# Restructuring the RMS sums of squares, the sample-column q/k scale broadcast, and the placement of adaLN weight and key-cache loads

A Trainium2 kernel in Tile, reviewed for correctness before it was run.

## The reference

~~~python
import functools
import jax, jax.numpy as jnp
from jax import lax
import numpy as np
D_MODEL = 1024
BATCH = 1
SEQ = 512
DEPTH = 1
DEC_BATCH = 8
DEC_SEQ = 1
PAST_LEN = 1024
PAGE_SIZE = 128
HEAD_DIM = 128
N_ATT_GROUPS = 3
HEADS_PER_GROUP = 4
WINDOWS = (128, 512, 2048)
DILATIONS = (1, 4, 16)
N_STEPS = 128
N_ATT_HEADS = N_ATT_GROUPS * HEADS_PER_GROUP
ATT_QKV = N_ATT_HEADS * HEAD_DIM
ATT_OUT = HEADS_PER_GROUP * HEAD_DIM
CHUNK = 128
SGU_WIDTH = 512
SGU_GROUPS = 8
SGU_GROUP_DIM = SGU_WIDTH // SGU_GROUPS
D_FF = -(-8 * D_MODEL // (3 * 256)) * 256
SPLITS = (ATT_QKV, 2 * ATT_QKV, 3 * ATT_QKV, 3 * ATT_QKV + SGU_WIDTH,
          3 * ATT_QKV + 2 * SGU_WIDTH, 3 * ATT_QKV + 2 * SGU_WIDTH + D_MODEL)
D_IN = 3 * ATT_QKV + 2 * SGU_WIDTH + 2 * D_MODEL
N_ADA = 6
EPS = 1e-6
NEG_INF = -1e30
kernel_name = "dilated_attn_sgu_gated_hybrid_step"
def rms_norm(x, w):
    xf = x.astype(jnp.float32)
    y = xf * lax.rsqrt(jnp.mean(xf * xf, axis=-1, keepdims=True) + EPS)
    return (y * w.astype(jnp.float32)).astype(x.dtype)
def layer_norm(x, w, b):
    xf = x.astype(jnp.float32)
    mu = jnp.mean(xf, axis=-1, keepdims=True)
    var = jnp.mean(jnp.square(xf - mu), axis=-1, keepdims=True)
    y = (xf - mu) * lax.rsqrt(var + EPS)
    return (y * w.astype(jnp.float32) + b.astype(jnp.float32)).astype(x.dtype)
def alibi_slopes():
    h = np.arange(1, N_ATT_HEADS + 1, dtype=np.float32)
    s = np.power(np.float32(2.0), -8.0 * h / N_ATT_HEADS).astype(np.float32)
    return jnp.asarray(s.reshape(N_ATT_GROUPS, HEADS_PER_GROUP))
def dilated_band_attention(q, k, v, slopes, dil):
    B, S, H, Dh = q.shape
    L = S // dil
    N = B * dil
    nb = -(-L // N_STEPS)
    Lp = nb * N_STEPS
    def to_blocks(t):
        t = t.reshape(B, L, dil, H, Dh).transpose(0, 2, 1, 3, 4).reshape(N, L, H, Dh)
        t = jnp.pad(t, ((0, 0), (0, Lp - L), (0, 0), (0, 0)))
        return t.reshape(N, nb, N_STEPS, H, Dh)
    def with_prev(t):
        prev = jnp.pad(t, ((0, 0), (1, 0), (0, 0), (0, 0), (0, 0)))[:, :-1]
        return jnp.concatenate([prev, t], axis=2)
    qb = to_blocks(q)
    kk = with_prev(to_blocks(k))
    vv = with_prev(to_blocks(v))
    s = jnp.einsum('nbqhd,nbkhd->nbhqk', qb, kk).astype(jnp.float32) * (HEAD_DIM ** -0.5)
    qi = jnp.arange(N_STEPS)[:, None]
    ki = jnp.arange(2 * N_STEPS)[None, :]
    dist = N_STEPS + qi - ki
    key_step = (jnp.arange(nb)[:, None, None] - 1) * N_STEPS + ki[None]
    valid = (dist >= 0) & (dist <= N_STEPS) & (key_step >= 0)
    bias = -slopes[:, None, None] * (dist * dil).astype(jnp.float32)
    s = jnp.where(valid[None, :, None], s + bias[None, None], NEG_INF)
    lse = jax.nn.logsumexp(s, axis=-1)
    p = jnp.exp(s - lse[..., None])
    o = jnp.einsum('nbhqk,nbkhd->nbqhd', p.astype(v.dtype), vv)
    def from_blocks(t):
        t = t.reshape(N, Lp, *t.shape[3:])[:, :L]
        t = t.reshape(B, dil, L, *t.shape[2:])
        t = jnp.swapaxes(t, 1, 2)
        return t.reshape(B, S, *t.shape[3:])
    return from_blocks(o), from_blocks(jnp.swapaxes(lse, 2, 3))
def dilated_cached_attention(q, k_new, v_new, kv_cache, slopes, dil):
    Lc = kv_cache.shape[1]
    T = q.shape[1]
    k_all = jnp.concatenate([kv_cache[:, :, 0].astype(k_new.dtype), k_new], axis=1)
    v_all = jnp.concatenate([kv_cache[:, :, 1].astype(v_new.dtype), v_new], axis=1)
    steps = jnp.arange(N_STEPS + 1)
    idx = Lc + jnp.arange(T)[:, None] - dil * steps[None, :]
    valid = idx >= 0
    idx = jnp.maximum(idx, 0)
    kg = k_all[:, idx]
    vg = v_all[:, idx]
    s = jnp.einsum('bthd,btjhd->bthj', q, kg).astype(jnp.float32) * (HEAD_DIM ** -0.5)
    s = s - slopes[:, None] * (dil * steps).astype(jnp.float32)
    s = jnp.where(valid[:, None, :], s, NEG_INF)
    lse = jax.nn.logsumexp(s, axis=-1)
    p = jnp.exp(s - lse[..., None])
    o = jnp.einsum('bthj,btjhd->bthd', p.astype(vg.dtype), vg)
    return o, lse
def merge_by_denominator(outs, lses):
    alpha = jax.nn.softmax(jnp.stack(lses, axis=0), axis=0)
    return jnp.einsum('gnth,gnthd->nthd', alpha.astype(outs[0].dtype), jnp.stack(outs, axis=0))
def attend_prompt(q, k, v):
    slopes = alibi_slopes()
    S = q.shape[1]
    outs, lses, states = [], [], []
    for g in range(N_ATT_GROUPS):
        o, lse = dilated_band_attention(q[:, :, g], k[:, :, g], v[:, :, g], slopes[g], DILATIONS[g])
        outs.append(o)
        lses.append(lse)
        lw = min(WINDOWS[g], S)
        states.append(jnp.stack([k[:, S - lw:, g], v[:, S - lw:, g]], axis=2))
    return merge_by_denominator(outs, lses), states
def attend_sample(q, k, v, cache1, cache2, cache3):
    slopes = alibi_slopes()
    caches = (cache1, cache2, cache3)
    outs, lses, states = [], [], []
    for g in range(N_ATT_GROUPS):
        o, lse = dilated_cached_attention(q[:, :, g], k[:, :, g], v[:, :, g], caches[g], slopes[g], DILATIONS[g])
        outs.append(o)
        lses.append(lse)
        states.append(jnp.stack([k[:, :, g], v[:, :, g]], axis=2))
    return merge_by_denominator(outs, lses), states
def sgu_prompt(vs, w_s, b_s):
    B, S, _ = vs.shape
    vr = vs.reshape(B, S // CHUNK, CHUNK, SGU_GROUPS, SGU_GROUP_DIM)
    wm = w_s * jnp.tril(jnp.ones((CHUNK, CHUNK), w_s.dtype))
    mixed = jnp.einsum('gts,bnsgc->bntgc', wm, vr) + b_s.T[:, :, None]
    return mixed.reshape(B, S, SGU_WIDTH)
def sgu_sample(vs, w_s, b_s):
    Bd, T, _ = vs.shape
    vr = vs.reshape(Bd, T, SGU_GROUPS, SGU_GROUP_DIM)
    wm = (w_s * jnp.tril(jnp.ones((CHUNK, CHUNK), w_s.dtype)))[:, :T, :T]
    mixed = jnp.einsum('gts,bsgc->btgc', wm, vr) + b_s[:, :T].T[:, :, None]
    return mixed.reshape(Bd, T, SGU_WIDTH)
def trunk_layer(x, c, attend, sgu, w_ada, b_ada, norm1_w, w_in, q_norm_w, k_norm_w,
                sgu_ln_w, sgu_ln_b, w_proj_att, w_proj_sgu, w_out, norm2_w, w_ffn_in, w_ffn_out):
    n, t = x.shape[0], x.shape[1]
    mod = (jax.nn.silu(c) @ w_ada + b_ada)[:, None, :]
    sh1, sc1, g1, sh2, sc2, g2 = jnp.split(mod, N_ADA, axis=-1)
    h = rms_norm(x, norm1_w) * (1 + sc1) + sh1
    z = h @ w_in
    q, k, v, u, vs, ga, gb = jnp.split(z, SPLITS, axis=-1)
    hs = (n, t, N_ATT_GROUPS, HEADS_PER_GROUP, HEAD_DIM)
    q = rms_norm(q.reshape(hs), q_norm_w[:, None, :])
    k = rms_norm(k.reshape(hs), k_norm_w[:, None, :])
    v = v.reshape(hs)
    y_att, att_state = attend(q, k, v)
    u = jax.nn.gelu(u, approximate=False)
    vs = layer_norm(jax.nn.gelu(vs, approximate=False), sgu_ln_w, sgu_ln_b)
    y_sgu = u * sgu(vs)
    merged = (jax.nn.sigmoid(ga) * (y_att.reshape(n, t, ATT_OUT) @ w_proj_att)
              + jax.nn.sigmoid(gb) * (y_sgu @ w_proj_sgu))
    x = x + g1 * (merged @ w_out)
    h2 = rms_norm(x, norm2_w) * (1 + sc2) + sh2
    a, b = jnp.split(h2 @ w_ffn_in, 2, axis=-1)
    x = x + g2 * ((jax.nn.silu(a) * b) @ w_ffn_out)
    return x, att_state, vs
def setup_inputs(seed: int = 0) -> dict:
    key = jax.random.key(seed)
    ks = jax.random.split(key, 24)
    f32 = jnp.float32
    def nrm(k, shape, scale):
        return jax.random.normal(k, shape, f32) * scale
    def cache(k, w):
        return nrm(k, (DEPTH, DEC_BATCH, min(w, PAST_LEN), 2, HEADS_PER_GROUP, HEAD_DIM), 1.0)
    return {
        "x_prompt": nrm(ks[0], (BATCH, SEQ, D_MODEL), 1.0),
        "x_sample": nrm(ks[1], (DEC_BATCH, DEC_SEQ, D_MODEL), 1.0),
        "cache_kv_w128": cache(ks[2], WINDOWS[0]),
        "cache_kv_w512": cache(ks[3], WINDOWS[1]),
        "cache_kv_w2048": cache(ks[4], WINDOWS[2]),
        "c_prompt": nrm(ks[5], (BATCH, D_MODEL), 1.0),
        "c_sample": nrm(ks[6], (DEC_BATCH, D_MODEL), 1.0),
        "w_ada": nrm(ks[7], (DEPTH, D_MODEL, N_ADA * D_MODEL), 0.5 * D_MODEL ** -0.5),
        "b_ada": nrm(ks[8], (DEPTH, N_ADA * D_MODEL), 0.01),
        "norm1_w": 1.0 + nrm(ks[9], (DEPTH, D_MODEL), 0.02),
        "w_in": nrm(ks[10], (DEPTH, D_MODEL, D_IN), D_MODEL ** -0.5),
        "q_norm_w": 1.0 + nrm(ks[11], (DEPTH, N_ATT_GROUPS, HEAD_DIM), 0.02),
        "k_norm_w": 1.0 + nrm(ks[12], (DEPTH, N_ATT_GROUPS, HEAD_DIM), 0.02),
        "sgu_ln_w": 1.0 + nrm(ks[13], (DEPTH, SGU_WIDTH), 0.02),
        "sgu_ln_b": nrm(ks[14], (DEPTH, SGU_WIDTH), 0.01),
        "w_spatial": nrm(ks[15], (DEPTH, SGU_GROUPS, CHUNK, CHUNK), CHUNK ** -0.5),
        "b_spatial": 1.0 + nrm(ks[16], (DEPTH, SGU_GROUPS, CHUNK), 0.1),
        "w_proj_att": nrm(ks[17], (DEPTH, ATT_OUT, D_MODEL), ATT_OUT ** -0.5),
        "w_proj_sgu": nrm(ks[18], (DEPTH, SGU_WIDTH, D_MODEL), SGU_WIDTH ** -0.5),
        "w_out": nrm(ks[19], (DEPTH, D_MODEL, D_MODEL), D_MODEL ** -0.5),
        "norm2_w": 1.0 + nrm(ks[20], (DEPTH, D_MODEL), 0.02),
        "w_ffn_in": nrm(ks[21], (DEPTH, D_MODEL, 2 * D_FF), D_MODEL ** -0.5),
        "w_ffn_out": nrm(ks[22], (DEPTH, D_FF, D_MODEL), D_FF ** -0.5),
    }
def reference(x_prompt, x_sample, cache_kv_w128, cache_kv_w512, cache_kv_w2048, c_prompt, c_sample,
              w_ada, b_ada, norm1_w, w_in, q_norm_w, k_norm_w, sgu_ln_w, sgu_ln_b, w_spatial, b_spatial,
              w_proj_att, w_proj_sgu, w_out, norm2_w, w_ffn_in, w_ffn_out):
    def layer_weights(l):
        return (w_ada[l], b_ada[l], norm1_w[l], w_in[l], q_norm_w[l], k_norm_w[l], sgu_ln_w[l], sgu_ln_b[l],
                w_proj_att[l], w_proj_sgu[l], w_out[l], norm2_w[l], w_ffn_in[l], w_ffn_out[l])
    xp = x_prompt
    p_kv1, p_kv2, p_kv3 = [], [], []
    for l in range(DEPTH):
        sgu = functools.partial(sgu_prompt, w_s=w_spatial[l], b_s=b_spatial[l])
        xp, st, _ = trunk_layer(xp, c_prompt, attend_prompt, sgu, *layer_weights(l))
        p_kv1.append(st[0])
        p_kv2.append(st[1])
        p_kv3.append(st[2])
    xs = x_sample
    s_kv1, s_kv2, s_kv3, s_v = [], [], [], []
    for l in range(DEPTH):
        attend = functools.partial(attend_sample, cache1=cache_kv_w128[l], cache2=cache_kv_w512[l],
                                   cache3=cache_kv_w2048[l])
        sgu = functools.partial(sgu_sample, w_s=w_spatial[l], b_s=b_spatial[l])
        xs, st, vrows = trunk_layer(xs, c_sample, attend, sgu, *layer_weights(l))
        s_kv1.append(st[0])
        s_kv2.append(st[1])
        s_kv3.append(st[2])
        s_v.append(vrows)
    return (xp, xs,
            jnp.stack(p_kv1), jnp.stack(p_kv2), jnp.stack(p_kv3),
            jnp.stack(s_kv1), jnp.stack(s_kv2), jnp.stack(s_kv3),
            jnp.stack(s_v))
_drawn_inputs = setup_inputs
def setup_inputs(seed=0):
    import zlib
    import numpy as np
    out = dict(_drawn_inputs(seed))
    spreads = {}
    factors = {'cache_kv_w128': 4.107,
     'b_ada': 3.93,
     'q_norm_w': 8.0,
     'k_norm_w': 11.034,
     'sgu_ln_w': 22.536,
     'sgu_ln_b': 47.989,
     'b_spatial': 4.002,
     'norm2_w': 8.0}
    for name, (base, spread) in spreads.items():
        noise = np.random.default_rng([zlib.crc32(name.encode()), seed]).standard_normal(out[name].shape)
        drawn = base * np.exp(spread * noise) if base else spread * noise
        out[name] = __import__('jax').numpy.asarray(drawn.astype(out[name].dtype))
    for name, factor in factors.items():
        out[name] = (out[name] * factor).astype(out[name].dtype)
    return out
~~~

## The kernel before

This version passed the check below.

Parts that the change does not touch are left out, as marked.

~~~python
from contextlib import ExitStack, nullcontext
import numpy as np
import concourse.bass as bass
import concourse.tile as tile
from concourse import mybir
from concourse._compat import with_exitstack
from concourse.masks import make_identity
F32 = mybir.dt.float32
F32R = mybir.dt.float32r
AF = mybir.ActivationFunctionType
ALU = mybir.AluOpType
AX = mybir.AxisListType
P = 128
T = 520
TP = 512
NS = 8
HT = 260
KD = 8
NFF = 22
EPS = 1e-6
NEG = -1e30
JC = 320
JA = 323
NFFP = 13
@with_exitstack
def hybrid_layer(ctx: ExitStack, tc: tile.TileContext, io: dict):
    nc = tc.nc
    dve, act, pe, pool, sp = nc.vector, nc.scalar, nc.tensor, nc.gpsimd, nc.sync
    cst = ctx.enter_context(tc.tile_pool(name="cst", bufs=1))
    wp = ctx.enter_context(tc.tile_pool(name="wp", bufs=3))
    tp = ctx.enter_context(tc.tile_pool(name="tp", bufs=1))
    sm = ctx.enter_context(tc.tile_pool(name="sm", bufs=2))
    dr = ctx.enter_context(tc.tile_pool(name="dr", bufs=1, space=bass.MemoryType.DRAM))
    pm = ctx.enter_context(tc.tile_pool(name="pm", bufs=4, space=bass.MemoryType.PSUM))
    early = ctx.enter_context(ExitStack())
    ca = early.enter_context(tc.tile_pool(name="ca", bufs=1))
    pa = ctx.enter_context(tc.tile_pool(name="pa", bufs=2, space=bass.MemoryType.PSUM))
    BUFS = {"pm": 10, "tr": 6, "tq": 13}
    def slot(tag, name, dtype=F32, shape=(P, T)):
        if tag == "ff":
            return pools["ff"].tile(list(shape), dtype, tag=tag, name=name)
        return tp.tile(list(shape), dtype, tag=tag, name=name, bufs=BUFS[tag])
    def slots(tag, name, n=KD, dtype=F32):
        t = tp.tile([P, n, T], dtype, tag=tag, name=name)
        return t, [t[:, i] for i in range(n)]
    def bank(tag, name, shape):
        pool_ = pm if tag == "mm" else pa
        return pool_.tile(list(shape), F32, tag=tag, name=name)
    def const(name, shape, src=None, eng=None, pl=None):
        t = (pl or cst).tile(list(shape), F32, tag=name, name=name)
# ... lines 51 to 56 left out
    def load(src, n):
        raw = wp.tile([P, 1024], F32, tag="raw", name="raw", bufs=5)
        sp.dma_start(out=raw[:, : n * P], in_=src)
        return raw, n
    def weights(raw, n):
        hi = wp.tile([P, 1024], F32R, tag="hi", name="hi")
        lo = wp.tile([P, 1024], F32R, tag="lo", name="lo")
        split(hi[:, : n * P], lo[:, : n * P], raw[:, : n * P])
        return hi, lo
    def mm3(ps, hi, lo, xs, half, first, last):
        n = len(xs)
        cols = slice(half * HT, half * HT + HT)
# ... lines 69 to 73 left out
    def product(hi, lo, xs, half):
        ps = bank("mm", "ps", (P, HT))
        mm3(ps, hi, lo, [(k, x[0], x[1]) for k, x in enumerate(xs)], half, True, True)
        return ps
    def linear(hi, lo, xs):
        return [product(hi, lo, xs, half) for half in range(2)]
    tasks = []
    def spawn(gen, delay=1):
        tasks.append([delay, gen])
    def tick():
        for t in list(tasks):
            t[0] -= 1
            if t[0] <= 0:
                n = next(t[1], None)
                if n is None:
                    tasks.remove(t)
                else:
                    t[0] = n
    jobs = []
    def job(src, fn, n=KD):
        jobs.append((src, n, fn))
    def run():
        raws, wq = [], []
        for i, (_, _, fn) in enumerate(jobs):
            while len(raws) < min(i + 5, len(jobs)):
                raws.append(load(*jobs[len(raws)][:2]))
            while len(wq) < min(i + 3, len(jobs)):
                wq.append(weights(*raws[len(wq)]))
            fn(*wq[i])
            tick()
        while tasks:
            tick()
    def behind(ins):
        return tc.issue_after(ins.ins) if ins else nullcontext()
    act_last = [None]
    def log_exp():
        with behind(act_last[0]):
            act.preload_act_table_set("natural_log_exp_and_others")
    def rsqrt(dst, a, tag, shape):
        y = slot(tag, "rs_y")[: shape[0], : shape[1]]
        t = slot(tag, "rs_t")[: shape[0], : shape[1]]
        act.activation(y, a, AF.Ln)
        act.activation(y, y, AF.Exp, scale=-0.5)
        dve.tensor_tensor(out=t, in0=y, in1=y, op=ALU.mult)
        dve.scalar_tensor_tensor(out=a, in0=t, scalar=-0.5, in1=a, op0=ALU.mult, op1=ALU.mult)
        return dve.scalar_tensor_tensor(out=dst, in0=a, scalar=1.5, in1=y, op0=ALU.add, op1=ALU.mult)
    cT = const("cT", (P, KD, 9), io["cT"], sp)
    ident = const("ident", (P, P))
    make_identity(nc, ident)
    ones = const("ones", (P, P))
    dve.memset(ones, 1.0)
    sel = const("sel", (P, P))
    dve.memset(sel, 0.0)
    for c in range(4):
        dve.memset(sel[32 * c : 32 * c + 1, :], 1.0)
    spread = cst.tile([P, 3, P], F32R, tag="spread", name="spread")
    dve.memset(spread.bitcast(F32), 0.0)
    low = const("low", (P, 1))
    dve.memset(low, 1.0)
    for g in range(3):
        dve.memset(spread[32 * g : 32 * g + 2, g].bitcast(F32), 1.0)
        dve.memset(spread[32 * g : 32 * g + 1, g].bitcast(F32), -1.0)
        dve.memset(low[32 * g : 32 * g + 1, :], 0.0)
    cs = const("cs", (P, KD, 32))
    dve.memset(cs, 0.0)
    act_last[0] = act.activation(cs[:, :, 0:9], cT, AF.Silu)
    log_exp()
    x_all, xt = slots("ys", "x")
    for f in range(KD):
        sp.dma_start(out=xt[f], in_=io["xT"][:, f])
    n1w = const("n1w", (P, KD), io["n1w"])
    bada = const("bada", (P, 12, 4), io["bada"])
    mod = const("mod", (P, 12, 4, 9))
    amod = const("amod", (P, 2, KD, 9))
    last_load, last_ada, last_h, turned = [None], [None], [None], [None]
    def ada_product(ps, pair, kh):
        w = wp.tile([P, 1024], F32, tag="raw", name="wada", bufs=5)
        last_load[0] = sp.dma_start(out=w, in_=io["wada"][pair, kh])
        for c in range(4):
            last_ada[0] = pe.matmul(ps[32 * c : 32 * c + 32, :], cs[:, 4 * kh + c, :], w[:, c * 256 : c * 256 + 256],
                                    start=(kh == 0), stop=(kh == 1), tile_position=(0, 32 * c))
    def ada_sum(ps, f0, n, tag="tr"):
        row = slot(tag, "adar", shape=(P, n * P))
        act.activation(row, ps, AF.Copy)
        yield 1
        pt = bank("t", "adat", (P, n, P))
        for j in range(n):
            turned[0] = pe.transpose(pt[:, j], row[:, j * P : j * P + P], ident)
        out = mod.rearrange("p g j b -> p (g j) b")[:, f0 : f0 + n]
        with behind(last_h[0]):
            dve.tensor_reduce(out=out, in_=pt.rearrange("p j (c b) -> p j b c", c=4)[:, :, 0:9], axis=AX.X, op=ALU.add)
        dve.tensor_tensor(out=out, in0=out, in1=bada.rearrange("p g j -> p (g j)")[:, f0 : f0 + n].unsqueeze(2)
                          .to_broadcast([P, n, 9]), op=ALU.add)
    def sh_sc(which, f):
        g = (0 if which == 0 else 6) + f // 2
        return mod[:, g, 2 * (f % 2)], mod[:, g, 2 * (f % 2) + 1]
    def gate(which, f):
        return mod[:, (4 if which == 0 else 10) + f // 4, f % 4]
    def scales(which, f0, n, nw):
        g = (0 if which == 0 else 6) + f0 // 2
        dve.scalar_tensor_tensor(out=amod[:, which, f0 : f0 + n].rearrange("p (g j) b -> p g j b", j=2),
                                 in0=mod[:, g : g + n // 2, 1::2], scalar=1.0,
                                 in1=nw[:, f0 : f0 + n].rearrange("p (g j) -> p g j", j=2).unsqueeze(3)
                                 .to_broadcast([P, n // 2, 2, 9]), op0=ALU.add, op1=ALU.mult)
    def modulate(which, f, x, rstd, c0, c1, hi, lo):
        sh = sh_sc(which, f)[0][:, 0:1]
        t = slot("tr", "modt")
        dve.scalar_tensor_tensor(out=t[:, c0:c1], in0=x[:, c0:c1], scalar=amod[:, which, f, 0:1], in1=rstd[:, c0:c1],
                                 op0=ALU.mult, op1=ALU.mult)
        act.activation(hi[:, c0:c1], t[:, c0:c1], AF.Identity, bias=sh)
        dve.scalar_tensor_tensor(out=lo[:, c0:c1], in0=t[:, c0:c1], scalar=sh,
                                 in1=hi[:, c0:c1].bitcast(F32), op0=ALU.add, op1=ALU.subtract)
    def modulate_samples(which, f0, n, x, rstd, h):
        s0 = (0 if which == 0 else 24) + 2 * f0
        fs = slice(f0, f0 + n)
        t = sm.tile([P, KD, NS], F32, tag="mods", name="mods", bufs=2)[:, :n]
        dve.tensor_tensor(out=t, in0=x[:, fs, TP:T], in1=rstd[:, TP:T].unsqueeze(1).to_broadcast([P, n, NS]), op=ALU.mult)
        dve.tensor_tensor(out=t, in0=t, in1=amod[:, which, fs, 1:9], op=ALU.mult)
        dve.tensor_tensor(out=t, in0=t, in1=mod.rearrange("p g j b -> p (g j) b")[:, s0 : s0 + 2 * n : 2, 1:9], op=ALU.add)
        last_h[0] = split(h[:, fs, TP:T], h[:, f0 + KD : f0 + KD + n, TP:T], t)
    def partial_sums(ps, sqs, first, last):
        for c, sq in enumerate(sqs):
            pe.matmul(ps[32 * c : 32 * c + 32, :], ones[:, 0:32], sq, start=first, stop=last, tile_position=(0, 32 * c))
    def total(ps, tag, rtag="tr"):
        part = slot(rtag, "part", shape=(P, HT))
        act.activation(part, ps, AF.Copy)
        out = bank(tag, "tot", (P, HT))
        pe.matmul(out, sel, part, start=True, stop=True)
        return out
    ss = [bank("s", "ss", (P, HT)) for _ in range(2)]
    for f0 in (0, 4):
        sqs = []
        for f in range(f0, f0 + 4):
            sq = slot("pm", "sq")
            act.activation(sq, xt[f], AF.Square)
            sqs.append(sq)
        for half in range(2):
            partial_sums(ss[half], [sq[:, half * HT : half * HT + HT] for sq in sqs], f0 == 0, f0 == 4)
    rstd1 = slot("tq", "rstd1")
    ms1 = slot("tq", "ms1")
    halves = [slice(0, HT), slice(HT, T)]
    for c, tot in zip(halves, [total(ss[half], "t", "tq") for half in range(2)]):
        dve.tensor_scalar(ms1[:, c], tot, 1.0 / 1024, EPS, op0=ALU.mult, op1=ALU.add)
    for c in halves:
        rms_last = rsqrt(rstd1[:, c], ms1[:, c], "tq", (P, HT))
    hs, lead, leadp = [], [], []
    h_all, h_f = slots("h", "h", 2 * KD, F32R)
    def h_of(f):
        dve.tensor_scalar(amod[:, 0, f], sh_sc(0, f)[1], 1.0, n1w[:, f : f + 1], op0=ALU.add, op1=ALU.mult)
        hs.append((h_f[f], h_f[KD + f]))
        modulate(0, f, xt[f], rstd1, 0, TP, *hs[f])
        modulate_samples(0, f, 1, x_all, rstd1, h_all)
    def lead_job(j, f):
        for half in range(2):
            mm3(leadp[j][half], *lead[j], [(f,) + hs[f]], half, f == 0, f == KD - 1)
    LEADS_AT, QUOTA = (0, 2, 3), 3
    units = []
    def ada_start(f):
        ps = bank("t", "ada", (P, 256))
        ada_product(ps, f, 0)
        ada_product(ps, f, 1)
        return ps
    nxt = ada_start(0)
    for f in range(KD):
        if f in LEADS_AT:
            j = len(lead)
            raw = load(io["win"][40 + j], KD)
            with behind(rms_last):
                lead.append(weights(*raw))
            leadp.append([bank("mm" if j < 2 else "s", "ps", (P, HT)) for _ in range(2)])
            units += [(k, j) for k in range(f)]
        ps, nxt = nxt, ada_start(f + 1) if f + 1 < KD else None
        for _ in ada_sum(ps, 2 * f, 2, "tq"):
            pass
        h_of(f)
        with behind((last_ada if f + 1 < KD else turned)[0]):
            for k, j in units[:QUOTA]:
                lead_job(j, k)
        del units[:QUOTA]
        units += [(f, j) for j in range(len(lead))]
    for k, j in units:
        lead_job(j, k)
    n2w = const("n2w", (P, KD))
    qw = const("qw", (P, 3))
    kw = const("kw", (P, 3))
    bias0 = const("bias0", (P, 4, 256), pl=ca)
    bias12 = const("bias12", (P, 4, 256), pl=ca)
    lnwb = ca.tile([P, NS, P], F32, tag="kt", name="lnwb", bufs=2).rearrange("p a b -> p (a b)")
    lnw, lnb = lnwb[:, :512], lnwb[:, 512:]
    wsp = ca.tile([P, 8, P], F32, tag="qb", name="wsp", bufs=2)
    tril = const("tril", (P, P), pl=ca)
    bsp = const("bsp", (P, 4, P), pl=ca)
    w00 = const("w00", (P, 4))
    after = last_load[0]
    def late(out, src):
        with behind(after):
            sp.dma_start(out=out, in_=src)
    def constants():
        late(qw, io["qw"])
        late(kw, io["kw"])
        late(turns, io["turns"])
        late(lnw, io["lnw"].to_broadcast([P, 512]))
        late(lnb, io["lnb"].to_broadcast([P, 512]))
        yield 1
        with behind(last_h[0]):
            dve.tensor_scalar_mul(qw, qw, float(np.float32(128.0) ** -0.5))
        late(wsp, io["wspT"])
        late(tril, io["tril"])
        yield 1
        with behind(last_h[0]):
            dve.tensor_tensor(out=wsp, in0=wsp, in1=tril.unsqueeze(1).to_broadcast([P, 8, P]), op=ALU.mult)
        late(bsp, io["bsp"])
        late(w00, io["w00"])
# ... lines 287 to 300 left out
    def sgu_norm():
        log_exp()
        for n in range(5):
# ... lines 304 to 307 left out
            bs = sm.tile([P, 6], F32, tag="bs", name="bs")
            mv = sm.tile([P, 2], F32, tag="mv", name="mv")
            dve.bn_stats(out=bs[:rows], in_=ps[:rows])
            dve.bn_aggr(out=mv[:rows], in_=bs[:rows])
            rs = sm.tile([P, 4], F32, tag="lrs", name="lrs")
# ... lines 313 to 326 left out
        for f in range(4):
# ... lines 328 to 336 left out
            pst = bank("t", "vst", (P, NS))
            pe.transpose(pst, vn[4][:NS, f * P : f * P + P], ident[:NS, :NS])
            dve.tensor_scalar(t[:, TP:], pst, w00[:, f : f + 1], bsp[:, f, 0:1], op0=ALU.mult, op1=ALU.add)
            dve.tensor_tensor(out=t, in0=t, in1=uT[f], op=ALU.mult)
            if f == 0:
                ysg.extend(slots("ys", "ysg", KD, F32R)[1])
            yh, yl = ysg[f], ysg[4 + f]
            split(yh, yl, t)
            yshl.append((yh, yl))
            if f % 2:
                yield 1
    yshl, ysg = [], []
    qs = const("qs", (P, 4, 3, NS))
    ks = const("ks", (P, 4, 3, NS))
    vs = const("vs", (P, 4, 3, NS))
    ys = const("yss", (P, 4, NS))
    turns = const("turns", (P, 264))
    turn = (turns[:, 0:P], turns[:, P : 2 * P])
    masks = (turns[:, 256:260], turns[:, 260:264])
    def order(ap, g):
        return ap if g == 0 else ap.rearrange("p (a r) -> p r a", r=4)
    normed = {}
    def qk_job(h, which, g):
        def fn(hi, lo):
            ps = linear(hi, lo, hs)
            z, sq = slot("tq", "z"), slot("tq", "zsq")
            for half in range(2):
                c = slice(half * HT, half * HT + HT)
                act.activation(z[:, c], ps[half], AF.Copy)
                act.activation(sq[:, c], ps[half], AF.Square)
            normed.setdefault((h, which), []).append((z, sq))
            if g == 2:
                spawn(qk_norm(h, which))
        job(io["win"][12 * which + 4 * g + h], fn)
    def qk_norm(h, which):
        raws = normed[h, which]
        rs = slot("tq", "rs")
        ssq = [bank("t", "ssq", (P, HT)) for _ in range(2)]
        for half in range(2):
            c = slice(half * HT, half * HT + HT)
            for g in range(3):
                pe.matmul(ssq[half][32 * g : 32 * g + 32, :], ones[:, 0:32], raws[g][1][:, c], start=True, stop=True,
                          tile_position=(0, 32 * g))
            dve.tensor_scalar(rs[0:96, c], ssq[half][0:96], 1.0 / 128, EPS, op0=ALU.mult, op1=ALU.add)
        rsqrt(rs[0:96], rs[0:96], "tr", (96, T))
        rh = slot("tr", "rh", F32R)
        rl = slot("tr", "rl", F32R)
        act.activation(rh[0:96], rs[0:96], AF.Copy)
        dve.scalar_tensor_tensor(out=rl[0:96], in0=rs[0:96], scalar=low[0:96, 0:1], in1=rh[0:96].bitcast(F32),
                                 op0=ALU.mult, op1=ALU.subtract)
        yield 1
        out = []
        w, small = (qw, qs) if which == 0 else (kw, ks)
        rsm = bank("s", "rsm", (P, 3, NS))
        for g in range(3):
            pe.matmul(rsm[:, g], spread[0:96, g], rl[0:96, TP:T], start=True, stop=True)
        for g in range(3):
            n, z, rb = slot("tq", "n"), raws[g][0], bank("t", "rb", (P, TP))
            pe.matmul(rb, spread[0:96, g], rl[0:96, :TP], start=True, stop=True)
            if g == 0:
                dve.scalar_tensor_tensor(out=n[:, :TP], in0=z[:, :TP], scalar=w[:, g : g + 1], in1=rb[:, :TP],
                                         op0=ALU.mult, op1=ALU.mult)
            else:
                dve.scalar_tensor_tensor(out=n[:, :TP].rearrange("p (r a) -> p r a", r=4),
                                         in0=order(z[:, :TP], g), scalar=w[:, g : g + 1],
                                         in1=order(rb[:, :TP], g), op0=ALU.mult, op1=ALU.mult)
            dve.scalar_tensor_tensor(out=small[:, h, g], in0=z[:, TP:], scalar=w[:, g : g + 1],
                                     in1=rsm[:, g], op0=ALU.mult, op1=ALU.mult)
            if which == 1:
                pool.dma_start(out=io["o_k"][4 * g + h], in_=n[:, :TP])
            out.append(n)
        normed[h, which] = out
        if which == 1:
            spawn(attend(h))
            spawn(sample(h))
    values = {}
    def v_job(h, g):
        def fn(hi, lo):
            ps = linear(hi, lo, hs)
            vt = slot("tr", "vt")
            if g == 0:
                act.activation(vt[:, 0:HT], ps[0], AF.Copy)
                act.activation(vt[:, HT:TP], ps[1][:, 0 : TP - HT], AF.Copy)
            else:
                o = vt[:, :TP].rearrange("p (r a) -> p r a", r=4)
                act.activation(o[:, :, 0:65], order(ps[0], g), AF.Copy)
                act.activation(o[:, :, 65:128], order(ps[1][:, 0 : TP - HT], g), AF.Copy)
            act.activation(vs[:, h, g], ps[1][:, TP - HT :], AF.Copy)
            pool.dma_start(out=io["o_v"][4 * g + h], in_=vt[:, :TP])
            spawn(value(h, g, vt))
        job(io["win"][24 + 4 * g + h], fn)
    def value(h, g, vt):
        pt = bank("t", "vtp", (P, 4, P))
        for i in range(4):
            pe.transpose(pt[:, i], vt[:, i * P : i * P + P], ident)
        v = slot("pm", "v", shape=(P, 4, P))
        dve.tensor_copy(v, pt)
        values[h, g] = v
        return
        yield
    def attend(h):
        q, k = normed[h, 0], normed[h, 1]
        p0 = [slot("pm", "p0", shape=(P, 2, 256)) for _ in range(2)]
        p12 = [slot("pm", "p12", shape=(P, 2, 256)) for _ in range(2)]
        st = [sm.tile([P, 2, 4], F32, tag=f"st{s}", name=f"st{s}") for s in range(2)]
        nm = [sm.tile([P, 4], F32, tag=f"nm{s}", name=f"nm{s}") for s in range(2)]
        oth = [None, None]
        for s, pp in ((0, p0), (1, p12)):
# ... lines 445 to 465 left out
            x = sm.tile([P, 4, 2, 4], F32, tag=f"x{s}", name=f"x{s}")
# ... lines 467 to 471 left out
            xo = sm.tile([P, 4, 2, 4], F32, tag=f"xo{s}", name=f"xo{s}")
            dve.tensor_tensor(out=xo, in0=px, in1=there.unsqueeze(1).unsqueeze(2).to_broadcast([P, 4, 2, 4]), op=ALU.mult)
            oth[1 - s] = sm.tile([P, 2, 4], F32, tag=f"so{s}", name=f"so{s}")
            dve.tensor_reduce(out=oth[1 - s].rearrange("p s a -> p a s"), in_=xo, axis=AX.X, op=ALU.add)
        yield 1
        for s, pp in ((0, p0), (1, p12)):
            o = oth[s]
            M = sm.tile([P, 4], F32, tag=f"M{s}", name=f"M{s}")
            e = sm.tile([P, 2, 4], F32, tag=f"e{s}", name=f"e{s}")
            w = sm.tile([P, 4], F32, tag=f"w{s}", name=f"w{s}")
# ... lines 482 to 490 left out
            for i in range(4):
                c0 = P if (s == 0 and i == 0) else 0
                a = pp[i // 2][:, i % 2, c0:]
                dve.tensor_scalar_mul(a, a, w[:, i : i + 1])
        yield 1
        v = [values[h, g] for g in range(3)]
        y = [None, None]
        for s, pp in ((1, p12), (0, p0)):
            blocks, ptbs = [], []
            for ii in range(2):
                pt = bank("s", "pt", (P, 4, P))
                bl = [(i, e) for i in (2 * ii, 2 * ii + 1) for e in range(2) if s or i or e]
                for i, e in bl:
                    pe.transpose(pt[:, 2 * (i % 2) + e], pp[ii][:, i % 2, e * P : e * P + P], ident)
                ptb = slot("tr", "ptb", shape=(P, 4, P))
                b0 = 4 - len(bl)
                act.activation(ptb[:, b0:], pt[:, b0:], AF.Copy)
                blocks += bl
                ptbs.append(ptb)
            yield 1
            y[s] = bank("t", f"y{s}", (P, 4, P))
            for i, e in blocks:
                val = v[0][:, i - 1 + e] if s == 0 else v[1 + e][:, i]
                pe.matmul(y[s][:, i], val, ptbs[i // 2][:, 2 * (i % 2) + e], start=((i, e - 1) not in blocks), stop=(e == 1))
            if s == 1:
                t = slot("tr", "yt")
                act.activation(t[:, :TP].rearrange("p (a r) -> p a r", r=4), y[1].rearrange("p r a -> p a r"), AF.Copy)
        dve.tensor_tensor(out=t[:, :TP], in0=y[0].rearrange("p i a -> p (i a)"), in1=t[:, :TP], op=ALU.add)
        split(yhl[h][0][:, :TP], yhl[h][1][:, :TP], t[:, :TP])
        done.append(h)
    qkp = const("qkp", (P, 4, 3, NS))
    yhl, yat, done = [], [], []
    def sample(h):
        if h == 0:
            yat.extend(slots("y", "yat", KD, F32R)[1])
        yhl.append((yat[h], yat[4 + h]))
        ps = bank("t", "qrow", (24, P))
        pe.transpose(ps, qs[:, h].rearrange("p g b -> p (g b)"), ident)
        qrow = slot("tr", "qrow", shape=(P, P))
        act.activation(qrow[:24], ps, AF.Copy)
        dq = dr.tile([3, 1024], F32, tag=f"dq{h}", name=f"dq{h}")
        act.dma_start(out=dq.rearrange("g (b d) -> (g b) d", d=P), in_=qrow[:24])
        dve.tensor_tensor(out=qkp[:, h], in0=qs[:, h], in1=ks[:, h], op=ALU.mult)
        sbias = slot("tr", "sbias")[:NS, :JA]
        pool.dma_start(out=sbias, in_=io["sbias"][:, h])
        ssc = sm.tile([P, 3, NS], F32, tag="ssc", name="ssc")
        def keys(g):
            rows = P if g < 2 else 64
            kt = ca.tile([P, NS, P], F32, tag="kt", name="kt", bufs=2)
            late(kt[:rows], io[f"ck{g}"][h])
            qb = ca.tile([P, NS, P], F32, tag="qb", name="qb", bufs=2)
            pool.dma_start(out=qb[:rows], in_=dq[g : g + 1].to_broadcast([rows, 1024]))
            return rows, kt, qb
        nxt = [keys(0), keys(1)]
        yield 3
        for g in range(3):
            rows, kt, qb = nxt.pop(0)
            for b in range(NS):
                dve.tensor_tensor_reduce(out=kt[:rows, b], in0=kt[:rows, b], in1=qb[:rows, b], scale=1.0, scalar=0.0,
                                         op0=ALU.mult, op1=ALU.add, accum_out=ssc[:rows, g, b : b + 1])
            if g == 0:
                nxt.append(keys(2))
            if g < 2:
                yield 1
        yield 1
        sps = bank("s", "sps", (NS, JA))
        for g in range(3):
            rows = P if g < 2 else 64
            pe.transpose(sps[:, g * P : g * P + rows], ssc[:rows, g], ident[:rows, :rows])
        for g in range(3):
            pe.matmul(sps[:, JC + g : JC + g + 1], qkp[:, h, g], ones[:, 0:1], start=True, stop=True)
        pr = slot("tr", "pr")[:NS, :JA]
        sst = sm.tile([NS, 4], F32, tag="sst", name="sst")
        dve.tensor_tensor_reduce(out=pr, in0=sps, in1=sbias, scale=1.0, scalar=-3.0e38, op0=ALU.add, op1=ALU.max,
                                 accum_out=sst[:, 0:1])
        dve.tensor_scalar_mul(sst[:, 1:2], sst[:, 0:1], -1.0)
        act.activation(pr, pr, AF.Exp, bias=sst[:, 1:2], accum_out=sst[:, 2:3])
        dve.reciprocal(sst[:, 3:4], sst[:, 2:3])
        act.activation(pr, pr, AF.Copy, scale=sst[:, 3:4])
        dp = dr.tile([NS, JA], F32, tag=f"dp{h}", name=f"dp{h}")
        act.dma_start(out=dp, in_=pr)
        pself = sm.tile([P, NS, 3], F32, tag="pself", name="pself")
        with nc.allow_non_contiguous_dma(reason="24 weights"):
            pool.dma_start(out=pself, in_=dp[:, JC:].unsqueeze(0).to_broadcast([P, NS, 3]))
        def vals(b0):
            n = min(3, NS - b0)
            kt = ca.tile([P, NS, P], F32, tag="kt", name="cv", bufs=2)
            vt = kt.rearrange("p b d -> p (b d)")[:, : n * JC].rearrange("p (b j) -> p b j", b=n)
            pool.dma_start(out=vt, in_=io["cvT"][h, :, b0 : b0 + n])
            qb = ca.tile([P, NS, P], F32, tag="qb", name="pb", bufs=2)
            pb = qb.rearrange("p b d -> p (b d)")[:, : n * JC].rearrange("p (b j) -> p b j", b=n)
            with nc.allow_non_contiguous_dma(reason="rows of 1280 bytes"):
                pool.dma_start(out=pb, in_=dp[b0 : b0 + n, :JC].unsqueeze(0).to_broadcast([P, n, JC]))
            return n, vt, pb
        nxt = [vals(0), vals(3)]
        yield 3
        for b0 in (0, 3, 6):
            n, vt, pb = nxt.pop(0)
            for b in range(n):
                dve.tensor_tensor_reduce(out=vt[:, b], in0=vt[:, b], in1=pb[:, b], scale=1.0, scalar=0.0, op0=ALU.mult,
                                         op1=ALU.add, accum_out=ys[:, h, b0 + b : b0 + b + 1])
            if b0 == 0:
                nxt.append(vals(6))
            if b0 < 6:
                yield 1
        vsp = sm.tile([P, NS, 3], F32, tag="vsp", name="vsp")
        dve.tensor_tensor(out=vsp, in0=vs[:, h].rearrange("p g b -> p b g"), in1=pself, op=ALU.mult)
        vsr = sm.tile([P, NS], F32, tag="vsr", name="vsr")
        dve.tensor_reduce(out=vsr, in_=vsp, axis=AX.X, op=ALU.add)
        dve.tensor_tensor(out=ys[:, h], in0=ys[:, h], in1=vsr, op=ALU.add)
        split(yhl[h][0][:, TP:], yhl[h][1][:, TP:], ys[:, h])
        done.append(h)
    for pss in leadp:
        gelu(vT, 0, pss)
    for f in (3,):
        job(io["win"][40 + f], lambda hi, lo: gelu(vT, 0, linear(hi, lo, hs)))
    for f in range(4):
        def u_fn(hi, lo, f=f):
            gelu(uT, 4, linear(hi, lo, hs))
            if f == 3:
                spawn(sgu_norm(), 1)
        job(io["win"][36 + f], u_fn)
    for h in range(4):
        for which in range(2):
            for g in range(3):
                qk_job(h, which, g)
        for g in range(3):
            v_job(h, g)
    def ada_rest():
        for grp in range(4, 12):
            ps = bank("t", "ada", (P, 512))
            for q in range(2):
                for kh in range(2):
                    ada_product(ps[:, q * 256 : q * 256 + 256], 2 * grp + q, kh)
                if q == 0:
                    yield 1
            yield from ada_sum(ps, 4 * grp, 4)
            yield 2 if grp % 2 else 1
    spawn(ada_rest(), 6)
    sgs = {}
    def gate_job(f, which):
        def fn(hi, lo):
            ps = linear(hi, lo, hs)
            t = slot("tq", "sig")
            for half in range(2):
                act_last[0] = act.activation(t[:, half * HT : half * HT + HT], ps[half], AF.Sigmoid)
            sgs[f, which] = t
        job(io["win"][44 + 8 * which + f], fn)
    ms = []
    mtags = ["pm"] * 10 + ["tq"] * 6
    def project_job(f):
        def fn(hi, lo):
            assert len(done) == 8 and len(yshl) == 4
            mh, ml = slot(mtags[2 * f], "mh", F32R), slot(mtags[2 * f + 1], "ml", F32R)
            t1, t2 = sgs[f, 0], sgs[f, 1]
            for half in range(2):
                c = slice(half * HT, half * HT + HT)
                for sg, k0, src in ((t2, 4, yshl), (t1, 0, yhl)):
                    ps = bank("mm", "ps", (P, HT))
                    mm3(ps, hi, lo, [(k0 + k, src[k][0], src[k][1]) for k in range(4)], half, True, True)
                    dve.tensor_tensor(out=sg[:, c], in0=ps, in1=sg[:, c], op=ALU.mult)
                dve.tensor_tensor(out=t1[:, c], in0=t1[:, c], in1=t2[:, c], op=ALU.add)
                split(mh[:, c], ml[:, c], t1[:, c])
            ms.append((mh, ml))
            if f == 0:
                pool.dma_start(out=io["o_ks"], in_=ks.rearrange("p h g b -> p (h g b)"))
                pool.dma_start(out=io["o_vs"], in_=vs.rearrange("p h g b -> p (h g b)"))
        job(io["wpj"][f], fn)
    LEAD = 6
    for f in range(KD + LEAD):
        if f >= LEAD:
            project_job(f - LEAD)
        if f < KD:
            gate_job(f, 0)
            gate_job(f, 1)
    xr, h2, xr_all, h2_all = [], [], [], []
    def residual(dst, ps, x, g, half):
        c0 = half * HT
        n = min(TP - c0, HT)
        dve.scalar_tensor_tensor(out=dst[:, c0 : c0 + n], in0=ps[:, :n], scalar=g[:, 0:1], in1=x[:, c0 : c0 + n],
                                 op0=ALU.mult, op1=ALU.add)
        if half:
            t = sm.tile([P, NS], F32, tag="rt", name="rt")
            dve.tensor_tensor(out=t, in0=ps[:, n:], in1=g[:, 1:9], op=ALU.mult)
            dve.tensor_tensor(out=dst[:, TP:], in0=t, in1=x[:, TP:], op=ALU.add)
    ss2 = {}
    def norm2(half):
        c = slice(half * HT, half * HT + HT)
        ss2 = bank("s", "ss2", (P, HT))
        for f0 in (0, 4):
            sqs = []
            for f in range(f0, f0 + 4):
                if f % 2 == 0:
                    sq = slot("tr", "sq2", shape=(P, 2, HT))
                act.activation(sq[:, f % 2], xr[f][:, c], AF.Square)
                sqs.append(sq[:, f % 2])
                yield 1
            partial_sums(ss2, sqs, f0 == 0, f0 == 4)
        tot = total(ss2, "t")
        log_exp()
        rstd2 = slot("tr", "rstd2")
        ms2 = slot("tr", "ms2")
        dve.tensor_scalar(ms2[:, c], tot, 1.0 / 1024, EPS, op0=ALU.mult, op1=ALU.add)
        rsqrt(rstd2[:, c], ms2[:, c], "tr", (P, HT))
        yield 1
        if half == 0:
            h2_all.append(slots("h", "h2", 2 * KD, F32R))
            h2.extend((h2_all[0][1][f], h2_all[0][1][KD + f]) for f in range(KD))
            scales(1, 0, KD, n2w)
        else:
            modulate_samples(1, 0, KD, xr_all[0][0], rstd2, h2_all[0][0])
        for f in range(KD):
            modulate(1, f, xr[f], rstd2, half * HT, min(half * HT + HT, TP), *h2[f])
            if f % 2:
                yield 1
    def out_job(f, half):
        def fn(hi, lo):
            if half == 0:
                if f == 0:
                    xr_all.append(slots("y", "xr"))
                    xr.extend(xr_all[0][1])
                pool.dma_start(out=xr[f], in_=io["xT"][:, f])
            ps = product(hi, lo, ms, half)
            residual(xr[f], ps, xr[f], gate(0, f), half)
            if f == 0:
                spawn(norm2(half), 0)
        job(io["wout"][f], fn)
    for half in range(2):
# ... lines 719 to 722 left out
    pools = {}
    gtags = ["ff"] * NFFP + ["tq"] * 13 + ["pm"] * (23 - NFFP)
    def ffn_job(i, which, halves):
        def fn(hi, lo):
            ps = [product(hi, lo, h2, half) for half in halves]
            if which == 0:
                pend[i] = []
                for p in ps:
                    s = slot("tr", "silu", shape=(P, HT))
                    act_last[0] = act.activation(s, p, AF.Silu)
                    pend[i].append(s)
                return
            if not pools:
                early.close()
                pools["ff"] = ctx.enter_context(tc.tile_pool(name="ffp", bufs=NFFP))
            if not gs:
                g8 = slots("ys", "g8", KD, F32R)[1]
                for j in range(4):
# ... lines 741 to 748 left out
    NPRE = 5
# ... lines 750 to 834 left out
_OUTS = {"o_y": (128, 8, T), "o_k": (12, 128, 512), "o_v": (12, 128, 512), "o_ks": (128, 96), "o_vs": (128, 96), "o_sgu": (8, 512)}
# ... lines 836 to 853 left out
def kernel(**inputs):
# ... lines 855 to 858 left out
    io = {k: nc.dram_tensor(k, v.shape, F32, kind="ExternalInput").ap() for k, v in arrays.items()}
    for k, shape in _OUTS.items():
        io[k] = nc.dram_tensor(k, shape, F32, kind="ExternalOutput").ap()
# ... lines 862 to 866 left out
~~~

## The change

The change takes work off the tensor engine and lets weight loads start earlier. Squares are now added elementwise in SBUF and summed across partitions by one all-ones matmul per half, in place of column-tiled partial sums and a selector. The three small matmuls that spread the sample columns' q/k scale become one matmul over a masked operand. The adaLN weight loads borrow the idle key-cache buffers at the start and run one pair ahead later, and the key-cache loads move from the sync queue to the gpsimd queue.

~~~diff
--- before.py
+++ after.py
@@ -121,20 +121,23 @@
     ident = const("ident", (P, P))
     make_identity(nc, ident)
     ones = const("ones", (P, P))
     dve.memset(ones, 1.0)
-    sel = const("sel", (P, P))
-    dve.memset(sel, 0.0)
-    for c in range(4):
-        dve.memset(sel[32 * c : 32 * c + 1, :], 1.0)
     spread = cst.tile([P, 3, P], F32R, tag="spread", name="spread")
     dve.memset(spread.bitcast(F32), 0.0)
     low = const("low", (P, 1))
     dve.memset(low, 1.0)
+    own = const("own", (P, 3))
+    dve.memset(own, 0.0)
+    spreads = cst.tile([P, P], F32R, tag="spreads", name="spreads")
+    dve.memset(spreads.bitcast(F32), 0.0)
     for g in range(3):
         dve.memset(spread[32 * g : 32 * g + 2, g].bitcast(F32), 1.0)
         dve.memset(spread[32 * g : 32 * g + 1, g].bitcast(F32), -1.0)
         dve.memset(low[32 * g : 32 * g + 1, :], 0.0)
+        dve.memset(own[32 * g : 32 * g + 32, g : g + 1], 1.0)
+        dve.memset(spreads[32 * g : 32 * g + 2].bitcast(F32), 1.0)
+        dve.memset(spreads[32 * g : 32 * g + 1].bitcast(F32), -1.0)
     cs = const("cs", (P, KD, 32))
     dve.memset(cs, 0.0)
     act_last[0] = act.activation(cs[:, :, 0:9], cT, AF.Silu)
     log_exp()
@@ -145,11 +148,15 @@
     bada = const("bada", (P, 12, 4), io["bada"])
     mod = const("mod", (P, 12, 4, 9))
     amod = const("amod", (P, 2, KD, 9))
     last_load, last_ada, last_h, turned = [None], [None], [None], [None]
-    def ada_product(ps, pair, kh):
-        w = wp.tile([P, 1024], F32, tag="raw", name="wada", bufs=5)
+    def ada_load(pair, kh, pl=wp, tag="raw", bufs=5):
+        w = pl.tile([P, 1024] if pl is wp else [P, NS, P], F32, tag=tag, name="wada", bufs=bufs)
+        if pl is not wp:
+            w = w.rearrange("p a b -> p (a b)")
         last_load[0] = sp.dma_start(out=w, in_=io["wada"][pair, kh])
+        return w
+    def ada_product(ps, w, kh):
         for c in range(4):
             last_ada[0] = pe.matmul(ps[32 * c : 32 * c + 32, :], cs[:, 4 * kh + c, :], w[:, c * 256 : c * 256 + 256],
                                     start=(kh == 0), stop=(kh == 1), tile_position=(0, 32 * c))
     def ada_sum(ps, f0, n, tag="tr"):
@@ -190,30 +197,22 @@
         dve.tensor_tensor(out=t, in0=x[:, fs, TP:T], in1=rstd[:, TP:T].unsqueeze(1).to_broadcast([P, n, NS]), op=ALU.mult)
         dve.tensor_tensor(out=t, in0=t, in1=amod[:, which, fs, 1:9], op=ALU.mult)
         dve.tensor_tensor(out=t, in0=t, in1=mod.rearrange("p g j b -> p (g j) b")[:, s0 : s0 + 2 * n : 2, 1:9], op=ALU.add)
         last_h[0] = split(h[:, fs, TP:T], h[:, f0 + KD : f0 + KD + n, TP:T], t)
-    def partial_sums(ps, sqs, first, last):
-        for c, sq in enumerate(sqs):
-            pe.matmul(ps[32 * c : 32 * c + 32, :], ones[:, 0:32], sq, start=first, stop=last, tile_position=(0, 32 * c))
-    def total(ps, tag, rtag="tr"):
-        part = slot(rtag, "part", shape=(P, HT))
-        act.activation(part, ps, AF.Copy)
+    def total(sq, tag):
         out = bank(tag, "tot", (P, HT))
-        pe.matmul(out, sel, part, start=True, stop=True)
+        pe.matmul(out, ones, sq, start=True, stop=True)
         return out
-    ss = [bank("s", "ss", (P, HT)) for _ in range(2)]
-    for f0 in (0, 4):
-        sqs = []
-        for f in range(f0, f0 + 4):
-            sq = slot("pm", "sq")
-            act.activation(sq, xt[f], AF.Square)
-            sqs.append(sq)
-        for half in range(2):
-            partial_sums(ss[half], [sq[:, half * HT : half * HT + HT] for sq in sqs], f0 == 0, f0 == 4)
+    sqs = []
+    for f in range(KD):
+        sqs.append(slot("pm", "sq"))
+        act.activation(sqs[f], xt[f], AF.Square)
+        if f:
+            dve.tensor_tensor(out=sqs[0], in0=sqs[0], in1=sqs[f], op=ALU.add)
     rstd1 = slot("tq", "rstd1")
     ms1 = slot("tq", "ms1")
     halves = [slice(0, HT), slice(HT, T)]
-    for c, tot in zip(halves, [total(ss[half], "t", "tq") for half in range(2)]):
+    for c, tot in zip(halves, [total(sqs[0][:, c], "t") for c in halves]):
         dve.tensor_scalar(ms1[:, c], tot, 1.0 / 1024, EPS, op0=ALU.mult, op1=ALU.add)
     for c in halves:
         rms_last = rsqrt(rstd1[:, c], ms1[:, c], "tq", (P, HT))
     hs, lead, leadp = [], [], []
@@ -227,12 +226,13 @@
         for half in range(2):
             mm3(leadp[j][half], *lead[j], [(f,) + hs[f]], half, f == 0, f == KD - 1)
     LEADS_AT, QUOTA = (0, 2, 3), 3
     units = []
+    homes = [(wp, "raw", 5)] * 4 + [(ca, "kt", 2)] * 2 + [(ca, "qb", 2)] * 2
     def ada_start(f):
         ps = bank("t", "ada", (P, 256))
-        ada_product(ps, f, 0)
-        ada_product(ps, f, 1)
+        for kh in range(2):
+            ada_product(ps, ada_load(f, kh, *homes[(2 * f + kh) % 8]), kh)
         return ps
     nxt = ada_start(0)
     for f in range(KD):
         if f in LEADS_AT:
@@ -383,14 +383,17 @@
         rl = slot("tr", "rl", F32R)
         act.activation(rh[0:96], rs[0:96], AF.Copy)
         dve.scalar_tensor_tensor(out=rl[0:96], in0=rs[0:96], scalar=low[0:96, 0:1], in1=rh[0:96].bitcast(F32),
                                  op0=ALU.mult, op1=ALU.subtract)
+        rls = sm.tile([P, 3, NS], F32R, tag="rls", name="rls")
+        dve.tensor_tensor(out=rls[0:96], in0=rl[0:96, TP:T].bitcast(F32).unsqueeze(1).to_broadcast([96, 3, NS]),
+                          in1=own[0:96].unsqueeze(2).to_broadcast([96, 3, NS]), op=ALU.mult)
         yield 1
         out = []
         w, small = (qw, qs) if which == 0 else (kw, ks)
         rsm = bank("s", "rsm", (P, 3, NS))
-        for g in range(3):
-            pe.matmul(rsm[:, g], spread[0:96, g], rl[0:96, TP:T], start=True, stop=True)
+        pe.matmul(rsm.rearrange("p g b -> p (g b)"), spreads[0:96], rls[0:96].rearrange("p g b -> p (g b)"),
+                  start=True, stop=True)
         for g in range(3):
             n, z, rb = slot("tq", "n"), raws[g][0], bank("t", "rb", (P, TP))
             pe.matmul(rb, spread[0:96, g], rl[0:96, :TP], start=True, stop=True)
             if g == 0:
@@ -536,9 +539,9 @@
         ssc = sm.tile([P, 3, NS], F32, tag="ssc", name="ssc")
         def keys(g):
             rows = P if g < 2 else 64
             kt = ca.tile([P, NS, P], F32, tag="kt", name="kt", bufs=2)
-            late(kt[:rows], io[f"ck{g}"][h])
+            pool.dma_start(out=kt[:rows], in_=io[f"ck{g}"][h])
             qb = ca.tile([P, NS, P], F32, tag="qb", name="qb", bufs=2)
             pool.dma_start(out=qb[:rows], in_=dq[g : g + 1].to_broadcast([rows, 1024]))
             return rows, kt, qb
         nxt = [keys(0), keys(1)]
@@ -616,18 +619,22 @@
                 qk_job(h, which, g)
         for g in range(3):
             v_job(h, g)
     def ada_rest():
+        ws = [ada_load(8, kh) for kh in range(2)]
+        yield 2
         for grp in range(4, 12):
             ps = bank("t", "ada", (P, 512))
             for q in range(2):
                 for kh in range(2):
-                    ada_product(ps[:, q * 256 : q * 256 + 256], 2 * grp + q, kh)
+                    ada_product(ps[:, q * 256 : q * 256 + 256], ws[kh], kh)
+                if 2 * grp + q < 23:
+                    ws = [ada_load(2 * grp + q + 1, kh) for kh in range(2)]
                 if q == 0:
                     yield 1
             yield from ada_sum(ps, 4 * grp, 4)
             yield 2 if grp % 2 else 1
-    spawn(ada_rest(), 6)
+    spawn(ada_rest(), 4)
     sgs = {}
     def gate_job(f, which):
         def fn(hi, lo):
             ps = linear(hi, lo, hs)
@@ -672,22 +679,18 @@
         if half:
             t = sm.tile([P, NS], F32, tag="rt", name="rt")
             dve.tensor_tensor(out=t, in0=ps[:, n:], in1=g[:, 1:9], op=ALU.mult)
             dve.tensor_tensor(out=dst[:, TP:], in0=t, in1=x[:, TP:], op=ALU.add)
-    ss2 = {}
     def norm2(half):
         c = slice(half * HT, half * HT + HT)
-        ss2 = bank("s", "ss2", (P, HT))
-        for f0 in (0, 4):
-            sqs = []
-            for f in range(f0, f0 + 4):
-                if f % 2 == 0:
-                    sq = slot("tr", "sq2", shape=(P, 2, HT))
-                act.activation(sq[:, f % 2], xr[f][:, c], AF.Square)
-                sqs.append(sq[:, f % 2])
-                yield 1
-            partial_sums(ss2, sqs, f0 == 0, f0 == 4)
-        tot = total(ss2, "t")
+        acc = slot("tr", "acc2", shape=(P, HT))
+        for f in range(KD):
+            sq = slot("tr", "sq2", shape=(P, HT)) if f else acc
+            act.activation(sq, xr[f][:, c], AF.Square)
+            if f:
+                (pool if f + 1 < KD else dve).tensor_tensor(out=acc, in0=acc, in1=sq, op=ALU.add)
+            yield 1
+        tot = total(acc, "t")
         log_exp()
         rstd2 = slot("tr", "rstd2")
         ms2 = slot("tr", "ms2")
         dve.tensor_scalar(ms2[:, c], tot, 1.0 / 1024, EPS, op0=ALU.mult, op1=ALU.add)
~~~

## The check

The check is the build for the chip, then a run in the instruction-level simulator with its race detector on. The run must end, and the outputs must be finite and agree with the reference within bounds. The ways it can end:

A. it passes
B. a data race: two accesses to the same memory (SBUF, PSUM or DRAM) that nothing orders, a PSUM bank conflict among them
C. a semaphore race: a wait that different increments can meet, or an increment or clear that is not ordered with a wait and can change what the wait sees
D. deadlock or hang: instructions wait on each other for ever, whether the build finds the cycle, the simulator stops, or the run times out
E. NaN or inf turns up in an output or on the way
F. wrong values: finite, but they differ from the reference by more than the check allows
G. a read of memory that was never written or still holds another tile's data, or an access out of bounds
H. the build refuses the kernel: no space, an operand or instruction that the hardware rules do not allow, or a check of the builder such as low-precision accumulation
I. the chip stops the program with an error

## The review, before the run

**Raw slots with prefetched adaLN weights.** This is the likeliest place for a slot deadlock.
- In `run()`, after job i's tick, raw tiles i+3 and i+4 are still unread. `ws` holds two more, so four of five slots are held.
- The next trip loads raw i+5 before `weights(i+3)`, which makes exactly five, equal to `bufs=5`.
- In `ada_rest`, the products read both `ws` tiles before the next pair is loaded, so a sixth is never needed.
- Pairs run 8 to 23, and `if 2 * grp + q < 23` stops the loads correctly.
- `spawn(ada_rest(), 4)` plus `yield 2` puts the first product at the old tick 6, so `mod` is filled on the same schedule.

**Borrowed `kt`/`qb` slots.** `homes[(2 * f + kh) % 8]` gives raw×4, kt×2, qb×2, twice over.
- The second round reuses slots whose PE readers come earlier in the code.
- `lnwb` and `wsp` are first written later, by `constants()`, and Tile orders those writes behind the PE reads.
- A `[P, NS, P]` tile flattened has the 1024 columns that `w[:, c * 256 : ...]` needs.

**Key cache on the gpsimd queue.** `sample(h+1)` starts about nine ticks after `sample(h)`, while two value tiles are still held. Its `kt` load must therefore wait for DVE reads that come later in the code.
- The paired `qb` load already waited this way on this same queue, and `vals` already loads `kt` from there.
- The pending DVE reads need only loads already issued, so no new cycle appears.

**Sample scale.** `rl` holds −rh in row 32g and the low part in row 32g+1.
- `own` keeps rows 32g..32g+31 for column group g. `spreads` has −1 and +1 in those two rows and 0 in the rest.
- Column (g, b) is therefore rh + low, as before.
- The other rows of `rl[0:96]` are written and finite, so the zeros are harmless.
- Multiplying an F32R value by 1 is exact.
- `rls` is written and read on 0:96 only, and both DVE inputs start at partition 0.
- One 24-column matmul with `start=True, stop=True` replaces three. `rsm[:, g]` reads the same layout.

**Sums of squares.** `sqs` takes eight of ten `pm` slots. `sqs[0]` gathers all eight squares, and `ones` (128×128) sums across partitions into every row.
- That equals the old selector result, and the divisor 1/1024 still fits.
- N = 260 fp32 columns stays within one bank. The Trainium skill's PSUM page allows 512.

**`norm2`.** `acc` plus one `sq` hold two `tr` slots, and only `acc` survives a yield. The old form held up to two across yields.
- There are still eight yields before `total`, so `xr[f]` is complete when it is squared.
- `(pool if f + 1 < KD else dve).tensor_tensor` touches SBUF only. The skill's GPSIMD page forbids only PSUM there.
- Tile orders the in-place chain across Pool and DVE.

**PSUM.** The `ss` and `ss2` tiles leave tag `s`, and `tot` stays on `t`. Pressure falls.

**SBUF space (least trust).** The visible tiles, with 32-byte padding, come to:

| Pool | Bytes per partition |
|---|---|
| wp | 45056 |
| tp | 126880 |
| ca | 27136 |
| cst | about 9792 |
| sm | about 3264 |
| Sum | about 212128 |

- The skill's SBUF page gives about 208 KiB usable, or 212992 bytes, which leaves about 864 less anything in the omitted lines.
- `spreads` replaces `sel` byte for byte. `own` adds 32 and `rls` adds 2×96, so growth is 224 bytes.
- About 640 bytes should remain. `ffp` (27040) still fits where `ca` was.

**Names.** `sel`, `partial_sums` and the outer `ss2` have no remaining use in the visible code.

Chances: A 84%, B 2%, C 1%, D 4%, E 1%, F 2%, G 1%, H 5%, I 0%.

Forecast: A

## The result

The version passed the check. It also gave the right result on a Trainium2 chip.

## Why

No run with a part left out is shown, so the explanation rests on the code and the passing result.

**adaLN prefetch in the `raw` tag.** The tag has `bufs=5`.
- In `run()`, trip i loads up to raw i+4 and splits up to raw i+2, so after its tick raws i+3 and i+4 are unread.
- A pair held in `ws` makes four tiles. The next trip loads raw i+5 before `weights(i+3)`, which makes five.
- `ada_product(ps[:, q * 256 : q * 256 + 256], ws[kh], kh)` reads both tiles before the next `ws = [...]` loads, so in the order of the code shown the count does not pass five.
- A prefetch two pairs deep would need seven. The scheduler might only wait there; whether it would deadlock was not run.
- The guard `if 2 * grp + q < 23` stops at pair 23. Without it the last pass would ask for pair 24. Pairs 0 to 7 are loaded by `ada_start` and 8 to 23 here.

**Borrowed `kt` and `qb` buffers.** The eight entries of `homes` serve sixteen loads, two full rounds.
- Each borrowed tile is read by `pe.matmul` in the same `ada_start` call. Every later tile of that slot, including `lnwb` and `wsp`, therefore comes after its last reader in code order. Tile derives the release from that reader.
- `ada_rest` calls `ada_load` with its default pool, so it stays out of the buffers that `sample` uses.

**Key loads on the gpsimd queue.** By tick counts, `sample(h+1)` starts nine ticks after `sample(h)`.
- On that tick `sample(h)`, which comes first in the task list, reads value block 0 and loads block 6. Blocks 3 and 6 then fill both `kt` slots.
- `keys(0)` of head h+1 is the waiter and comes earlier in the code. The reads of block 3 by DVE, one tick later, are the holder's release.
- Those reads need `vt` and `pb`, whose loads were issued before the waiter on the same queue, so this part of the chain runs one way.
- The `qb` load beside it already waited like this in the version that passed.

**Sample-column scale.** `rl` holds −rh in row 32g and rs − rh in the other rows of group g, because `low` is 0 only in row 32g.
- `own` keeps group g's 32 rows for column block g, and `spreads` weighs the first row by −1, the second by +1 and the rest by 0. The sum is rs again, up to any rounding of the low part.
- Zero weights are safe only if what they meet is finite: `rl[0:96]` and `rls[0:96]` are written whole, and the matmul stops at row 96. A matmul over all 128 rows would have read `rls` rows that nothing wrote.
- Setting `own` in row 32g alone would have dropped the low part and left only the rounded value.

**Sums of squares.** `dve.tensor_tensor(out=sqs[0], in0=sqs[0], in1=sqs[f], op=ALU.add)` gathers eight squares over all 520 columns, and `ones` sums the 128 partitions into every row.
- That is 1024 terms, matching `1.0 / 1024`. Keeping `sel` as the operand would have summed only four rows.
- In `norm2`, `acc` is both input and output of each add on Pool and of the last on DVE. Tile's dependency tracking orders the chain. The eight yields remain, one after each square, so each `xr[f]` is squared on the same tick as in the version that passed; the loop that queues the `out_job` calls is among the lines left out.

**SBUF.** The growth is 224 bytes per partition: `own` 32 and `rls` 2×96, with `spreads` taking the size of `sel`.

The evidence does not settle how many bytes were left, whether any slot wait was close to a cycle, or whether the change is faster.

## On a chip

A simulator pass alone leaves open how silicon treats the chained in-place adds on gpsimd and the masked F32R matmul. Here the stated chip run closed this for the inputs it used, by giving the right result. This rests on the code and that result.

## The review in hindsight

The forecast was right. The deciding step was the slot count: "The next trip loads raw i+5 before `weights(i+3)`, which makes exactly five, equal to `bufs=5`", followed by the check that both `ws` tiles are read before the next pair is loaded.

The second was the queue argument, "The paired `qb` load already waited this way on this same queue", which tied the moved load to a wait that had already passed.

There is one small flaw of presentation. The SBUF table is introduced as "the visible tiles", yet its `cst` and `sm` rows leave out `own` and `rls`, which are added only afterwards. The final figure of about 640 bytes is consistent. It cannot be checked against the build, since no allocation report is shown.

## What to carry to other kernels

When a prefetch shares a tag with another stream, count the unread tiles of both at the moment just before the older one is consumed, and compare with `bufs`. When a buffer is borrowed, check that the borrower's last reader comes before the next owner's first write in code order, and that no later phase borrows again. When several small matmuls are merged by masking, check that every row met by a zero weight was written and is finite, and that the mask keeps every row that carries part of the value.
